# A change to a kernel

A Trainium2 kernel in raw Bass. Each change is traced through the code before it is run; then its result is given, and at the end why.

## The inputs

From the reference program:

~~~python
D_MODEL = 1024
BATCH = 1
SEQ = 256
DEPTH = 1
DEC_BATCH = 8
DEC_SEQ = 8
PAST_LEN = 2048
PAGE_SIZE = 128
HGRN_HEADS = 4
HGRN_DK = 128
HGRN_DV = 128
GLA_HEADS = 4
GLA_DK = 64
GLA_DV = 128
GLA_GATE_RANK = 16
GLA_GATE_NORMALIZER = 16.0
CHUNK = 16
N_EXPERTS = 32
TOP_K = 4
D_FF = D_MODEL
SWIGLU_LIMIT = 7.0
SWIGLU_ALPHA = 1.702
EPS = 1e-6
HK = HGRN_HEADS * HGRN_DK
HV = HGRN_HEADS * HGRN_DV
GK = GLA_HEADS * GLA_DK
GV = GLA_HEADS * GLA_DV
SPLITS = (HK, HK, HV, HV, GK, GK, GV, GLA_GATE_RANK, GV, D_MODEL, D_MODEL)
P_TOTAL = HK + HK + HV + HV + GK + GK + GV + GLA_GATE_RANK + GV + D_MODEL + D_MODEL
kernel_name = "hgrn2_gla_gated_merge_moe_adaln_step"
_drawn_inputs = setup_inputs
def setup_inputs(seed: int = 0) -> dict:
    key = jax.random.key(seed)
    ks = jax.random.split(key, 32)
    def nrm(k, shape, s):
        return jax.random.normal(k, shape, jnp.float32) * s
    D = D_MODEL
    return {
        "x_prompt": nrm(ks[0], (BATCH, SEQ, D), 1.0),
        "x_sample": nrm(ks[1], (DEC_BATCH, DEC_SEQ, D), 1.0),
        "c_prompt": nrm(ks[2], (BATCH, D), 1.0),
        "c_sample": nrm(ks[3], (DEC_BATCH, D), 1.0),
        "state_hgrn": nrm(ks[4], (DEPTH, DEC_BATCH, HGRN_HEADS, HGRN_DK, HGRN_DV), 0.1),
        "state_gla": nrm(ks[5], (DEPTH, DEC_BATCH, GLA_HEADS, GLA_DK, GLA_DV), 0.1),
        "ada_w": nrm(ks[6], (DEPTH, D, 6 * D), 0.5 * D ** -0.5),
        "ada_b": nrm(ks[7], (DEPTH, 6 * D), 0.01),
        "norm1_g": 1.0 + nrm(ks[8], (DEPTH, D), 0.02),
        "norm2_g": 1.0 + nrm(ks[9], (DEPTH, D), 0.02),
        "w_in": nrm(ks[10], (DEPTH, D, P_TOTAL), D ** -0.5),
        "hgrn_lb": 1.0 + nrm(ks[11], (DEPTH + 1, HK), 0.1),
        "hgrn_norm_g": 1.0 + nrm(ks[12], (DEPTH, HGRN_DV), 0.02),
        "gla_gate_w2": nrm(ks[13], (DEPTH, GLA_GATE_RANK, GK), GLA_GATE_RANK ** -0.5),
        "gla_gate_b": nrm(ks[14], (DEPTH, GK), 0.01),
        "gla_norm_g": 1.0 + nrm(ks[15], (DEPTH, GLA_DV), 0.02),
        "w_branch_h": nrm(ks[16], (DEPTH, HV, D), HV ** -0.5),
        "w_branch_g": nrm(ks[17], (DEPTH, GV, D), GV ** -0.5),
        "w_out": nrm(ks[18], (DEPTH, D, D), D ** -0.5),
        "router_w": nrm(ks[19], (DEPTH, D, N_EXPERTS), D ** -0.5),
        "router_b": nrm(ks[20], (DEPTH, N_EXPERTS), 0.01),
        "exp_w_gu": nrm(ks[21], (DEPTH, N_EXPERTS, D, 2 * D_FF), D ** -0.5),
        "exp_b_gu": nrm(ks[22], (DEPTH, N_EXPERTS, 2 * D_FF), 0.01),
        "exp_w_dn": nrm(ks[23], (DEPTH, N_EXPERTS, D_FF, D), D_FF ** -0.5),
        "exp_b_dn": nrm(ks[24], (DEPTH, N_EXPERTS, D), 0.01),
        "final_g": 1.0 + nrm(ks[25], (D,), 0.02),
    }
def setup_inputs(seed=0):
    import zlib
    import numpy as np
    out = dict(_drawn_inputs(seed))
    spreads = {}
    factors = {'norm2_g': 3.266,
     'hgrn_norm_g': 8.0,
     'gla_gate_b': 8.0,
     'gla_norm_g': 8.0,
     'router_b': 5.639,
     'exp_b_gu': 8.0,
     'exp_b_dn': 61.337,
     'final_g': 7.611}
    for name, (base, spread) in spreads.items():
        noise = np.random.default_rng([zlib.crc32(name.encode()), seed]).standard_normal(out[name].shape)
        drawn = base * np.exp(spread * noise) if base else spread * noise
        out[name] = __import__('jax').numpy.asarray(drawn.astype(out[name].dtype))
    for name, factor in factors.items():
        out[name] = (out[name] * factor).astype(out[name].dtype)
    return out
~~~

## The kernel

This version passes the check below. Parts that the changes do not touch are left out, as marked.

~~~python
from contextlib import ExitStack
import numpy as np
import concourse.bass as bass
from concourse import mybir
F32 = mybir.dt.float32
BF16 = mybir.dt.bfloat16
I32 = mybir.dt.int32
ACT = mybir.ActivationFunctionType
ALU = mybir.AluOpType
AX = mybir.AxisListType.X
ds = bass.ds
P = 128
D = 1024
DC = D // P
TP, NSEQ, TSQ = 256, 8, 8
T = TP + NSEQ * TSQ
TILES = [(0, 128), (128, 128), (256, 64)]
NROW = 1 + NSEQ
H = 4
RANK = 16
E = 32
TOPK = 4
CAP = 32
CH = 32
NCH = TP // CH
MAXEXTRA = TOPK * T // CAP
NI = E + MAXEXTRA + 1
# ... lines 28 to 33 left out
NSLOT, SLOT = 12, 2048
NAHEAD = 8
GRP = P // CAP
HALF = D // GRP
LATE0 = 4808
ARENA = 21200
QT = T // 4
REC_BANKS = (0, 1, 2, 3, 4)
CONST_COLS = {}
def _constants():
# ... lines 44 to 57 left out
    first = np.where(t < TP, t % CH == 0, t % TSQ == 0)
# ... lines 59 to 80 left out
GROUPS = [
# ... lines 82 to 96 left out
def _turns():
# ... lines 98 to 103 left out
    first = ["ada1"] + blocks(1) + ["adaT1", "ada2", "adaT2"]
    out += [(n, o, (6 - (len(first) - 1 - i)) % 7) for i, (n, o) in enumerate(owned(first))]
    out += [(n, o, 5 + i % 2) for i, (n, o) in enumerate(owned(sum((FILL[k] for k in FILL if k[0] < 4), [])))]
    out += [(n, o, bank) for (n, o), bank in zip(owned(blocks(4)[:6]), (5, 6, 0, 1, 2, 3))]
    out += [(f"nrm{n}", "v", (4, 0, 1, 2)[n]) for n in range(4)]
    out += [(n, o, bank) for (n, o), bank in zip(owned(blocks(4)[6:]), (5, 6))]
    out += [(n, o, 5 + i % 2) for i, (n, o) in enumerate(owned(sum((FILL[k] for k in FILL if k[0] >= 4), [])))]
    rest = (["mb6", "mb7"] + [f"bh{f}" for f in range(6)] + [f"nrm{n}" for n in range(4, 8)] + ["bh6", "bh7"]
            + [f"bg{f}" for f in range(8)]
            + [f"out{f}" for f in range(4)] + ["lsh"] + [f"out{f}" for f in range(4, 8)])
# ... lines 114 to 120 stand in the diff
def taken_count(n):
    return sum(1 for _, o, _ in TURNS[:n + 1] if o == TURNS[n][1])
def slot_plan():
    plan, used = [], 0
    last = [g[2][-1][0] for g in GROUPS]
# ... lines 126 to 141 left out
TURNOF = 5
assert TURNOF * IT_SLOTS % NRING == 0 and (E - 2) % TURNOF == 0
SLOT0 = NPRE % NSLOT
def build(nc, a):
    ctx = ExitStack()
    with ctx:
# ... lines 148 to 152 left out
        xT = sb("xT", [P, DC, T])
        vtok = sb("vtok", [P, 3, D])
        gates = sb("gates", [P, 2 * H, T])
# ... lines 156 to 160 left out
        itemtab = sb("itemtab", [1, 2 * E + 1], I32)
# ... lines 162 to 178 left out
        assert LATE0 + 5 * SLOT <= spot[0] <= LATE0 + 6 * SLOT
        Sst = early(NCH * P).rearrange("p (c v) -> p c v", c=NCH)
        small = early(2 * T)
        gla = early(6 * T).rearrange("p (a u t) -> p a u t", a=3, u=2)
        early_w = [arena[:, 6 * H * T + m * SLOT:6 * H * T + (m + 1) * SLOT].rearrange("p (k c) -> p k c", k=2) for m in range(2)]
        def late(s):
            return arena[:, LATE0 + s * SLOT:LATE0 + (s + 1) * SLOT]
        cT = Sst[:, 0:1, :].rearrange("p a b -> p (a b)")[:, 0:DC * NROW].rearrange("p (c r) -> p c r", c=DC)
# ... lines 187 to 195 stand in the diff
        HT = H * T
        def units(ap, n):
            return ap.rearrange("p (u t) -> p u t", u=n)
        br = [
            dict(n=4, D=units(cut(0, HT), 4), B=units(cut(HT, HT), 4), q=units(cut(2 * HT, HT), 4),
                 k=units(cut(3 * HT, HT), 4), kd=units(cut(4 * HT, HT), 4), qs=units(cut(5 * HT, HT), 4)),
            dict(n=2, D=gla[:, 0, :, :], B=units(cut(0, 2 * T), 2), q=gla[:, 1, :, :], k=gla[:, 2, :, :],
# ... lines 203 to 209 left out
        def C(name, rows=P):
            at, n = CONST_COLS[name]
            return consts[0:rows, at:at + n]
# ... lines 213 to 222 left out
        SelWT = take(T)
        gtok, h2g = take(HALF), take(HALF)
        gbuf, ubuf, sbuf_, actb = (take(HALF) for _ in range(4))
        OHI, ohi_from = take(NI), take(NI)
        assert off[0] <= 2 * HT
        off[0] = 2 * HT
        bgu = take(1024).bitcast(BF16)
        bdn = take(HALF)
        actT, dng = take(HALF), take(HALF)
        posI = take(3 * NI).rearrange("p (a i) -> p a i", a=3)
        wI = take(3 * NI).rearrange("p (a i) -> p a i", a=3)
# ... lines 234 to 245 stand in the diff
        ngt = rtake(1)
# ... lines 247 to 260 stand in the diff
        slot_landed = [sem(f"slot_landed{n}") for n in range(NSLOT)]
        late_landed = [sem(f"late_landed{n}") for n in range(NAHEAD)]
        slot_used = sem("slot_used")
        turn_filled = sem("turn_filled")
        taken = {"v": sem("turn_taken_by_vector"), "s": sem("turn_taken_by_scalar")}
# ... lines 266 to 284 left out
        prompt_state_out, sample_state_out, y_out = sem("prompt_state_out"), sem("sample_state_out"), sem("y_out")
        norms_done, merged_done, x_updated = sem("norms_done"), sem("merged_done"), sem("x_updated")
        u_scaled, h2_scaled, h2_ready, h2_samples = sem("u_scaled"), sem("h2_scaled"), sem("h2_ready"), sem("h2_samples")
        x2sq_added, r4_ready, logits_scaled, x3_updated = (sem("x2sq_added"), sem("r4_ready"), sem("logits_scaled"),
# ... lines 289 to 292 left out
        comb_ready = sem("comb_ready")
# ... lines 294 to 297 left out
        selw_ready, selw_flipped, selw_copied = sem("selw_ready"), sem("selw_flipped"), sem("selw_copied")
        act_flipped, act_copied, dn_ready, dn_copied = sem("act_flipped"), sem("act_copied"), sem("dn_ready"), sem("dn_copied")
        scattered, summed = sem("scattered"), sem("summed")
        x3sq_ready, ss3_ready, scale3_ready, root3_ready, y_ready = (sem("x3sq_ready"), sem("ss3_ready"), sem("scale3_ready"),
                                                                    sem("root3_ready"), sem("y_ready"))
# ... lines 303 to 311 left out
        def wait_taken(eng, n):
            owner = TURNS[n][1]
            eng.wait_ge(taken[owner], taken_count(n))
        def bank_of(name):
            return banks[TURNS[TURN[name]][2]]
        def wait_filled(eng, name):
            eng.wait_ge(turn_filled, TURN[name] + 1)
# ... lines 319 to 338 left out
        SCATTER = [4, 5, 6, 7, 0, 1, 2, 3]
        FEATURES = [2 * (n % GRP) + n // GRP for n in range(DC)]
        @block.sync
        def _(sp):
# ... lines 343 to 360 left out
            def w_in(gi):
                c0, w, _ = GROUPS[gi]
# ... lines 363 to 366 left out
            sp.dma_start(cT, a["cT"]).then_inc(c_landed, 16)
            for x in range(2):
                sp.dma_start(xT[:, 4 * x:4 * x + 4, :], a["xT"][:, 4 * x:4 * x + 4, :]).then_inc(x_landed[x], 16)
            ada_half(0)
            for s in range(2):
                sp.dma_start(early_w[s], w_first(s)).then_inc(early_landed[s], 16)
# ... lines 373 to 375 left out
            sp.dma_start(consts[:, NFIRST:NCONST], a["consts"][:, NFIRST:NCONST]).then_inc(rest_landed, 16)
# ... lines 377 to 385 left out
            def load(e, s, place):
                w = weight(place, s)
                if s < DC:
                    src = a["exp_w_gu"][0, ds(e, 1), s * P:(s + 1) * P, :].rearrange("a p c -> p (a c)")
                    dst = weight_buffer(w)
                else:
                    k = 2 * (s - DC)
                    src = a["exp_w_dn"][0, ds(e, 1), k * P:(k + 2) * P, :].rearrange("a (p k) c -> p (a k) c", p=P)
                    dst = weight_buffer(w).rearrange("p (k c) -> p k c", k=2)
                sp.dma_start(dst, src).then_inc(weight_landed(w), 16)
            def wait_read(s, last):
                if s == 7:
                    sp.wait_ge(gu_ready, last + 1)
                elif s == 11:
                    sp.wait_ge(dn_ready, last + 1)
                else:
                    sp.wait_ge(slot_used, last * 10 + (USED0 + (s if s < 7 else s - 1) + 1))
            def fetch(at, place):
                e, before_last, last = expert_at(at), last_item(at - 2), last_item(at - 1)
                for s in range(IT_SLOTS):
# ... lines 406 to 409 left out
                    load(e, s, place)
            def expert_at(place):
                at = slice(place + E + 1, place + E + 2) if isinstance(place, int) else ds(place + (E + 1), 1)
                return sp.value_load(itemtab[0:1, at], min_val=0, max_val=E - 1)
            def last_item(e):
                at = slice(e + 1, e + 2) if isinstance(e, int) else ds(e + 1, 1)
                return sp.value_load(itemtab[0:1, at], min_val=1, max_val=NI - 1) - 1
            for s in range(IT_SLOTS):
                wait_slot(NPRE + s)
# ... lines 419 to 434 stand in the diff
                load(1, s, 1)
            with sp.Fori(0, (E - 2) // TURNOF) as turn:
                for x in range(TURNOF):
                    fetch(turn * TURNOF + (2 + x), 2 + x)
            for x in range(4):
                sp.wait_ge(y_ready, x + 1)
                sp.dma_start(a["yT"][:, 2 * x:2 * x + 2, :], xT[:, 2 * x:2 * x + 2, :]).then_inc(y_out, 16)
            sp.wait_ge(y_out, 64)
        @block.gpsimd
        def _(pool):
# ... lines 445 to 459 left out
            for ui, (b, u) in enumerate(UNITS):
                pool.wait_ge(chain_done, ui + 1)
                if b == 0:
                    pool.dma_start(a["hgrn_prompt"][0, 0, u, :, :], Sst[:, NCH - 1, :]).then_inc(prompt_state_out, 16)
                else:
                    for hh in range(2):
                        pool.dma_start(a["gla_prompt"][0, 0, 2 * u + hh, :, :],
                                       Sst[64 * hh:64 * hh + 64, NCH - 1, :]).then_inc(prompt_state_out, 16)
# ... lines 468 to 482 left out
            pool.wait_ge(prompt_state_out, 16 * 4 + 32 * 2)
# ... lines 484 to 492 left out
        def _(pe):
            mm = nc.tensor.matmul
            ident = C("ident")
            slot = [0]
            def open_turn(name):
                n = TURN[name]
                bank = TURNS[n][2]
                last = [m for m in range(n) if TURNS[m][2] == bank]
                if last:
                    wait_taken(pe, last[-1])
                return banks[bank]
# ... lines 504 to 574 left out
            def z_block(name):
# ... lines 576 to 585 left out
                _, c, w = GROUPS[gi][2][names.index(name)]
                s0 = GROUP_SLOT[gi]
                b = open_turn(name)
                for k in range(DC):
# ... lines 590 to 592 left out
                    if name in ("hi2", "gv2"):
                        t0, tn = TILES[2]
# ... lines 595 to 597 left out
                    elif name[:2] in ("hi", "gv"):
                        t0, tn = TILES[int(name[2])]
# ... lines 600 to 623 left out
            def wait_all_turns():
                for o in "vs":
                    pe.wait_ge(taken[o], sum(1 for _, x, _ in TURNS if x == o))
            bATT, bKD, bO, bU = banks[0], banks[1], banks[2], banks[3:5]
            def recurrence(bi):
                pe.wait_ge(ops_ready, bi + 1)
                pe.wait_ge(pads_set, 1)
                for ui, (b, u) in enumerate(UNITS):
# ... lines 632 to 664 left out
                    for (_, _, hh, n, p0, dk) in heads:
# ... lines 666 to 674 left out
                        for s in range(NSEQ):
                            t0 = TP + s * TSQ
# ... lines 677 to 682 left out
                        for x in range(2):
                            r0 = 32 * x
                            last = mm(bU[x][p0:p0 + dk, :], kdtok[r0:r0 + 32, 2, p0:p0 + dk],
                                      vblk[r0:r0 + 32, :, :].rearrange("p a b -> p (a b)"), start=True, stop=True,
                                      tile_position=(r0, p0))
# ... lines 688 to 750 left out
            def quarter_sums(b, src, start, stop):
                for g in range(4):
                    ins = mm(b[CH * g:CH * g + CH, 0:QT], ones[:, 0:CH], src[:, g * QT:(g + 1) * QT], start=start, stop=stop,
                             tile_position=(0, CH * g))
# ... lines 755 to 823 left out
            def part(g):
                return slice(CAP * g, CAP * g + CAP)
# ... lines 826 to 845 left out
            def flip_weights(j):
                pe.wait_ge(selw_ready, j + 1)
                for p, (t0, tn) in enumerate(TILES):
                    last = nc.tensor.transpose(banks[3][:, t0:t0 + tn], SelW[0:tn, p, :], ident[0:tn, 0:tn])
                last.then_inc(selw_flipped, 1)
            def wait_weights(s, place):
                pe.wait_ge(weight_landed(weight(place, s)), weight_count(place, s))
            def item(i, place):
# ... lines 854 to 856 left out
                bias = bgu.rearrange("p (m c) -> p m c", m=2)
                for g in range(GRP):
                    mm(out[part(g), :, :], bsel[0:96, :], bias[0:96, :, columns(g)], start=True, stop=False,
                       tile_position=(0, CAP * g))
                for k in range(DC):
                    wait_weights(k, place)
                    w = weight_buffer(weight(place, k)).rearrange("p (m c) -> p m c", m=2)
                    for g in range(GRP):
                        last = mm(out[part(g), :, :], h2g[:, chunk(k)], w[:, :, columns(g)], start=False, stop=(k == DC - 1),
                                  tile_position=(0, CAP * g))
# ... lines 867 to 869 left out
                pe.wait_ge(selw_copied, i + 1)
# ... lines 871 to 877 left out
                for k in range(DC):
                    if k % 2 == 0:
                        wait_weights(DC + k // 2, place)
# ... lines 881 to 888 left out
                flip_weights(i + 1)
            X = NI
            b = open_turn("count")
            for s in range(3):
                mm(b[0:E, 0:2], sel[:, s, :], ones[:, 0:2], start=(s == 0), stop=False)
            mm(b[0:E, 1:2], C("tie", 1), ones[0:1, 0:1], start=False, stop=False)
# ... lines 895 to 906 stand in the diff
            pe.wait_ge(places_ready, 1)
            b = open_turn("place")
            mm(b[0:E, 0:1], places_upto[0:E, 0, 0:E], nitems[0:E, 0, :], start=True, stop=True)
            mm(b[0:E, 1:2], places_upto[0:E, 0, 1:E + 1], nitems[0:E, 0, :], start=True, stop=True)
# ... lines 911 to 940 stand in the diff
            for x in range(2):
                with pe.Fori(first[x], first[x + 1]) as i:
                    item(i, x)
            for p0 in range(2, E, TURNOF):
                _, n = nc.values_load_multi_w_load_instructions(itemtab[0:1, p0:p0 + TURNOF + 1],
                                                                engines=[mybir.EngineType.PE], min_val=0, max_val=NI - 1)
# ... lines 947 to 949 left out
            count = first_item(E)
            pe.wait_ge(dn_copied, count + 1)
            pe.wait_ge(selw_copied, count + 1)
            pe.wait_ge(h2g_copied, count + 1)
            scatter(count, 0)
            for g in range(GRP):
                last = mm(banks[g][:, 0:T], dng[part(g), P:2 * P], SelWT[part(g), :], start=True, stop=True,
                          tile_position=(CAP * g, 0))
            last.then_inc(scattered, 1)
            for n in range(8):
                pe.wait_ge(x3sq_ready, n + 1)
                last = quarter_sums(banks[SCATTER[0]], hT[:, FEATURES[n], :], n == 0, n == 7)
            last.then_inc(ss3_ready, 1)
# ... lines 963 to 969 stand in the diff
            S = Steps(act, scalar_step)
            A = nc.scalar.activation
            act.dma_start(consts[:, 0:NFIRST], a["consts"][:, 0:NFIRST]).then_inc(consts_landed, 16)
            act.dma_start(vec[:, :], a["vec"]).then_inc(consts_landed, 16)
            act.wait_ge(c_landed, 16)
            A(csig, cT, ACT.Sigmoid).then_inc(csig_ready, 1)
            for x in range(2):
                act.wait_ge(x_landed[x], 16)
                A(hT[:, 4 * x:4 * x + 4, :], xT[:, 4 * x:4 * x + 4, :], ACT.Square, scale=ROOT_SCALE).then_inc(xsq_ready, 1)
            MODS = ["A", "B", "1", "2"]
            def copy_mod(i):
                wait_filled(act, f"ada{MODS[i]}")
                if i:
                    wait_taken(act, TURN[f"adaT{MODS[i - 1]}"])
                w = 256 if i < 2 else 512
                A(modsb[:, 0:w], bank_of(f"ada{MODS[i]}")[:, 0:w], ACT.Copy).then_inc(taken["s"], 1)
            act.wait_ge(consts_landed, 32)
            wait_filled(act, "ss1")
            A(small[:, 0:T], bank_of("ss1")[:, 0:T], ACT.Sqrt, bias=C("eps")).then_inc(taken["s"], 1)
# ... lines 989 to 991 left out
            A(lbt[:, 0:2, :], lbt[:, 0:2, :], ACT.Exp).then_inc(lbexp_ready, 1)
            scratch, sig_names = [0], []
            def sig_scratch(name):
                m = scratch[0]
                wait_filled(act, name)
                if m >= 2:
                    wait_taken(act, TURN[sig_names[m - 2]])
# ... lines 999 to 1001 left out
                A(small[:, (m % 2) * T:(m % 2 + 1) * T], bank_of(name)[:, 0:T], ACT.Sigmoid).then_inc(sig_ready, 1)
# ... lines 1003 to 1005 left out
            for u in range(4):
                wait_filled(act, f"hf{u}")
                A(br[0]["k"][:, u, :], bank_of(f"hf{u}")[:, 0:T], ACT.Sigmoid).then_inc(taken["s"], 1)
            def branch_exps(bi):
                o = br[bi]
                w0 = 3 * bi
                if bi == 0:
                    act.wait_ge(exp_wanted, 1)
                    A(o["D"], o["D"], ACT.Ln).then_inc(exp_ready, 1)
                for j, (dst, sign) in enumerate((("D", 1.0), ("qs", 1.0), ("D", -1.0), ("D", 1.0))):
# ... lines 1016 to 1019 left out
                    A(o[dst], o[src], ACT.Exp, scale=sign).then_inc(exp_ready, 1)
# ... lines 1021 to 1084 left out
            A(small[:, 0:T], small[:, 0:T], ACT.Sqrt).then_inc(root_ready, 1)
            for f in range(DC):
                act.wait_ge(x_updated, f + 1)
                if f >= 3:
                    act.wait_ge(x2sq_added, f - 2)
                A(sq[f % 2 + 1 if f else 0], xT[:, f, :], ACT.Square, scale=ROOT_SCALE).then_inc(x2sq_ready, 1)
                if f == 4:
                    wait_filled(act, "lsh")
                    A(lsh, bank_of("lsh")[0:NROW, 0:E], ACT.Copy).then_inc(taken["s"], 1)
            wait_filled(act, "logits")
            A(logT, bank_of("logits")[0:E, 0:T], ACT.Copy).then_inc(taken["s"], 1)
            wait_filled(act, "ss2")
            A(r4, bank_of("ss2")[:, 0:QT], ACT.Sqrt, bias=C("eps")).then_inc(taken["s"], 1)
            for f in range(DC):
                act.wait_ge(h2_scaled, f // 2 + 1)
                A(hT[:, f, 0:TP], hT[:, f, 0:TP], ACT.Identity, bias=modT[:, 24 + f, 0:1]).then_inc(h2_ready, 1)
            act.wait_ge(rexp_wanted, 1)
            A(comb, comb, ACT.Exp).then_inc(rexp_ready, 1)
            for q in range(2):
                for p, (t0, tn) in enumerate(TILES):
                    wait_filled(act, f"tok{p}{q}")
                    A(h2tok[0:tn, p, q * 512:(q + 1) * 512], bank_of(f"tok{p}{q}")[0:tn, :], ACT.Copy).then_inc(taken["s"], 1)
            def copy_gathered(j):
                act.wait_ge(gathered, j + 1)
                A(gtok, banks[0][:, 0:HALF], ACT.Copy).then_inc(gtok_copied, 1)
            def copy_flipped(j):
                act.wait_ge(gtok_flipped, j + 1)
                A(h2g, banks[0][:, HALF:2 * HALF], ACT.Copy).then_inc(h2g_copied, 1)
            def copy_weights(flips):
                act.wait_ge(selw_flipped, flips)
                A(SelWT, banks[3][:, 0:T], ACT.Copy).then_inc(selw_copied, 1)
            def item(i):
                act.wait_ge(gate_clamped, i + 1)
                A(sbuf_, gbuf, ACT.Sigmoid, scale=ALPHA).then_inc(swish_ready, 1)
                copy_gathered(i + 1)
                act.wait_ge(act_flipped, i + 1)
                A(actT, banks[2][:, 0:HALF], ACT.Copy).then_inc(act_copied, 1)
                copy_flipped(i + 1)
                act.wait_ge(dn_ready, i + 1)
                A(dng, banks[2][:, HALF:2 * HALF], ACT.Copy).then_inc(dn_copied, 1)
# ... lines 1125 to 1129 left out
            A(dng, bdn, ACT.Copy).then_inc(dn_copied, 1)
            wait_taken(act, TURN["place"])
            count = act.value_load(itemtab[0:1, E:E + 1], min_val=E, max_val=NI - 1)
            with act.Fori(0, count) as i:
                item(i)
            for n in range(8):
# ... lines 1136 to 1142 stand in the diff
            step = S.then_wait
            TT, TS, STT = nc.vector.tensor_tensor, nc.vector.tensor_scalar, nc.vector.scalar_tensor_tensor
            nc.vector.memset(ones[:, :], 1.0).then_inc(ones_set, 1)
            step(nc.vector.memset(cpad, 0.0))
            nc.vector.memset(vtok[64:128, 2, :], 0.0)
            dve.wait_ge(csig_ready, 1)
            TT(cpad[:, :, 0:NROW], cT, csig, ALU.mult).then_inc(cond_ready, 1)
            dve.wait_ge(xsq_ready, 1)
            step(TT(hT[:, 0:2, :], hT[:, 0:2, :], hT[:, 2:4, :], ALU.add))
            dve.wait_ge(xsq_ready, 2)
            step(TT(hT[:, 4:6, :], hT[:, 4:6, :], hT[:, 6:8, :], ALU.add))
            TT(hT[:, 0:2, :], hT[:, 0:2, :], hT[:, 4:6, :], ALU.add).then_inc(xsq_summed, 1)
            dve.wait_ge(consts_landed, 32)
            def lower_bounds():
                lb2 = V("lb").rearrange("p (l h) -> p l h", l=2)
                step(TT(lbt[:, 2, :], lb2[:, 0, :], lb2[:, 1, :], ALU.max))
                TT(lbt[:, 0:2, :], lb2, lbt[:, 2:3, :].broadcast_to([P, 2, H]), ALU.subtract).then_inc(lbexp_wanted, 1)
# ... lines 1160 to 1164 left out
            def half_mod_bias(h):
# ... lines 1166 to 1173 left out
                dve.wait_ge(taken["v"], taken_count(TURN[f"adaT{'AB'[h]}"]))
            def add_mod_bias(i):
# ... lines 1176 to 1178 left out
                bias = V("ada_b")[:, 16 * i:16 * i + 16].rearrange("p (g j) -> p j g", j=4).unsqueeze(3)\
                    .broadcast_to([P, 4, 4, NROW])
                TT(o, v, bias, ALU.add).then_inc(taken["v"], 1)
# ... lines 1182 to 1184 left out
            def modulate(gain, shift, ready, first):
                for k0 in range(first, first + 4, 2):
# ... lines 1187 to 1194 left out
                    TT(hs, hs, bs(shift), ALU.add).then_inc(ready, 1)
            r0 = small[:, 0:T]
            wait_taken(dve, TURN["ss1"])
# ... lines 1198 to 1351 left out
            def norm_roots(half):
                dve.wait_ge(o_summed, 4 * half + 4)
                TS(small[:, 0:T], banks[7][:, 0:T], 1.0 / P, EPS, ALU.mult, ALU.add).then_inc(root_wanted, 1)
            def norm_inverse(half):
                dve.wait_ge(root_ready, half + 1)
                nc.vector.reciprocal(small[:, 0:T], small[:, 0:T]).then_inc(norms_done, 1)
            def normalise(half):
                for n in range(4 * half, 4 * half + 4):
                    wait_filled(dve, f"nrm{n}")
                    TT(gates[:, n, :], gates[:, n, :], bank_of(f"nrm{n}")[:, 0:T], ALU.mult).then_inc(taken["v"], 1)
            def merge_first(f):
                wait_filled(dve, f"bh{f}")
                TT(merged[:, f, :], ma[:, f, :], bank_of(f"bh{f}")[:, 0:T], ALU.mult).then_inc(taken["v"], 1)
# ... lines 1365 to 1371 left out
            dve.wait_ge(taken["s"], taken_count(TURN["mb7"]))
# ... lines 1373 to 1379 left out
            for f in range(DC):
                wait_filled(dve, f"bg{f}")
                TT(mb[:, f, :], mb[:, f, :], bank_of(f"bg{f}")[:, 0:T], ALU.mult).then_inc(taken["v"], 1)
                dve.wait_ge(taken["v"], taken_count(TURN[f"bg{f}"]))
                TT(merged[:, f, :], merged[:, f, :], mb[:, f, :], ALU.add).then_inc(merged_done, 1)
            def split_bias(part):
# ... lines 1386 to 1390 left out
                elif part == 2:
                    TS(bgu[32:64, :], bguf[32:64, :], 1.0, None, ALU.mult)
                    step(TS(bgu[64:96, :], bguf[64:96, :], 1.0, None, ALU.mult))
                elif part == 3:
                    step(TT(bguf[64:96, :], bguf[64:96, :], bgu[64:96, :], ALU.subtract))
                    step(TS(bgu[64:96, :], bguf[64:96, :], 1.0, None, ALU.mult))
            for f in range(DC):
                wait_filled(dve, f"out{f}")
# ... lines 1399 to 1408 stand in the diff
                   modT[:, 32 + f, 1:NROW].unsqueeze(2).broadcast_to([P, NSEQ, TSQ]), ALU.mult).then_inc(u_scaled, 1)
                if f >= 2:
                    dve.wait_ge(x2sq_ready, f)
                    if f >= 3:
                        dve.wait_ge(x2sq_added, f - 2)
                    TT(sq[0], sq[0], sq[(f - 1) % 2 + 1], ALU.add).then_inc(x2sq_added, 1)
                if 3 <= f < 7:
                    split_bias(f - 3)
            wait_taken(dve, TURN["ss2"])
            nc.vector.reciprocal(r4, r4).then_inc(r4_ready, 1)
# ... lines 1419 to 1435 left out
            dve.wait_ge(taken["v"], taken_count(TURN["lflip"]))
# ... lines 1437 to 1464 left out
            TS(posm, bank_of("rank")[:, 0:3 * E].rearrange("p (a e) -> p a e", a=3), 1.0, None, ALU.add).then_inc(taken["v"], 1)
            dve.wait_ge(taken["v"], taken_count(TURN["rank"]))
            step(TT(posm, posm, sel, ALU.mult))
            TS(posm, posm, -1.0, None, ALU.add).then_inc(comb_ready, 1)
            dve.wait_ge(comb_ready, 1)
            for p in range(3):
                ins = TS(Sel[:, p, :], C("slot_no")[:, 0:CAP], posm[:, p, 0:1], None, ALU.is_equal)
            ins.then_inc(sel_ready, 1)
            TS(bsel[0:96, :], ones[0:96, 0:CAP], C("first96", 96), None, ALU.mult).then_inc(bsel_ready, 1)
            nc.vector.memset(places_upto[0:E, 0, 0:1], 0.0)
            wait_filled(dve, "count")
            b = bank_of("count")
            TS(smaller[0:E, 0, :], b[0:E, 2:2 + E], b[0:E, 1:2], None, ALU.is_gt).then_inc(keys_compared, 1)
# ... lines 1478 to 1483 stand in the diff
            TS(place_of[0:E, 0, :], b[0:E, 1:97], C("rank_at_col", E), None, ALU.is_equal).then_inc(taken["v"], 1)
            nc.vector.tensor_tensor_scan(places_upto[0:E, 0, 1:E + 1], ones[0:E, 0:E], at_place[0:E, 0, :], 0.0,
                                         ALU.mult, ALU.add).then_inc(places_ready, 1)
            wait_filled(dve, "place")
            b = bank_of("place")
            TS(itemtab[0:1, 0:2 * E + 1], b[0:1, 2:3 + 2 * E], 1.0, None, ALU.mult)
            TS(bounds[0:E, 0, :], b[0:E, 0:2], 1.0, None, ALU.mult).then_inc(taken["v"], 1)
            dve.wait_ge(taken["v"], taken_count(TURN["place"]))
            TT(startrep[0:E, 0, :], bounds[0:E, 0, 0:1].broadcast_to([E, P]), ones[0:E, :], ALU.mult)
# ... lines 1493 to 1501 stand in the diff
            wait_filled(dve, "xitems")
            TS(OHI[0:96, :], bank_of("xitems")[0:96, X:2 * X], 1.0, None, ALU.mult)
            STT(frow[:, 0, :], bank_of("xitems")[:, 0:X], 1.0, C("item_no"), ALU.mult, ALU.subtract).then_inc(taken["v"], 1)
            wait_filled(dve, "xpos")
            dve.wait_ge(taken["v"], taken_count(TURN["xitems"]))
            b = bank_of("xpos")
            STT(posI[:, 0:2, :], frow.broadcast_to([P, 2, X]), float(CAP), b[:, 0:2 * X].rearrange("p (a i) -> p a i", a=2),
                ALU.mult, ALU.add)
            STT(posI[0:64, 2, :], frow[0:64, 0, :], float(CAP), b[0:64, 2 * X:3 * X], ALU.mult, ALU.add)\
                .then_inc(taken["v"], 1)
            wait_filled(dve, "xcomb")
            b = bank_of("xcomb")
            TS(wI[:, 0:2, :], b[:, 0:2 * X].rearrange("p (a i) -> p a i", a=2), 1.0, None, ALU.mult)
            TS(wI[0:64, 2, :], b[0:64, 2 * X:3 * X], 1.0, None, ALU.mult).then_inc(taken["v"], 1)
            dve.wait_ge(taken["v"], taken_count(len(TURNS) - 1))
            nc.vector.memset(yacc[:, :, :], 0.0).then_inc(summed, 1)
            def col(tab, p, j):
                return tab[:, p, j:j + 1] if isinstance(j, int) else tab[:, p, ds(j, 1)]
            def select(j):
                for p in range(3):
                    ins = TS(Sel[:, p, :], C("slot_no")[:, 0:CAP], col(posI, p, j), None, ALU.is_equal)
                ins.then_inc(sel_ready, 1)
            def select_bias(j):
                c = OHI[0:96, j:j + 1] if isinstance(j, int) else OHI[0:96, ds(j, 1)]
                TS(bsel[0:96, :], ones[0:96, 0:CAP], c, None, ALU.mult).then_inc(bsel_ready, 1)
            def add_scattered(i, x):
                dve.wait_ge(scattered, i * 2 + (x + 1))
                acc = yacc[:, :, :].rearrange("p (g x) t -> p g x t", x=2)[:, :, x, :]
                TT(acc, acc, upper[:, :, 0:T], ALU.add).then_inc(summed, 1)
            def item(i):
# ... lines 1532 to 1534 left out
                TS(gbuf, banks[1][:, 0:HALF], LIMIT, None, ALU.min).then_inc(gate_clamped, 1)
# ... lines 1536 to 1547 left out
            count = dve.value_load(itemtab[0:1, E:E + 1], min_val=E, max_val=NI - 1)
# ... lines 1549 to 1553 left out
            dve.wait_ge(summed, count * 2 + 1)
# ... lines 1555 to 1558 left out
            for f in range(DC):
                STT(xT[:, f, 0:TP], yacc[:, f, 0:TP], modT[:, 40 + f, 0:1], xT[:, f, 0:TP], ALU.mult, ALU.add)
            step(TT(xT[:, :, TP:T], xT[:, :, TP:T], yacc[:, :, TP:T], ALU.add))
            for n, f in enumerate(FEATURES):
                dve.wait_ge(scattered, count * 2 + (1 + n // GRP))
                b = banks[SCATTER[n]]
                TT(yacc[:, f, TP:T].rearrange("p (b t) -> p b t", t=TSQ), b[:, TP:T].rearrange("p (b t) -> p b t", t=TSQ),
                   modT[:, 40 + f, 1:NROW].unsqueeze(2).broadcast_to([P, NSEQ, TSQ]), ALU.mult).then_inc(S.sem, 1)
                S.n += 1
                STT(xT[:, f, 0:TP], b[:, 0:TP], modT[:, 40 + f, 0:1], xT[:, f, 0:TP], ALU.mult, ALU.add)
# ... lines 1569 to 1575 stand in the diff
                          V("final")[:, f:f + 1], lower[:, :, 0:QT], ALU.mult, ALU.mult)
                if f % 2:
                    ins.then_inc(y_ready, 1)
def kernel(**inputs):
# ... lines 1580 to 1603 left out
    first = arrays["ada_w"][:, :, 0:SLOT].reshape(1, D, 2, 2, 512).transpose(0, 1, 3, 2, 4).reshape(1, D, SLOT)
# ... lines 1605 to 1619 left out
~~~

## The check

Each version is built for the chip and then run in the instruction-level simulator with its race detector on. The run must end, and the outputs must be finite and agree with the reference within bounds. A version can fail by a data race, a semaphore race, a deadlock, NaN or inf, wrong values, a read of memory that it has not written, or a refusal by the build. The simulator fills memory that was never written with NaN and refuses most reads of bytes that still belong to an earlier tile. The race detector takes semaphore waits and drains, with what follows from them, as order. Queue order serves between TensorE's matmuls and transposes, except in the row-tile case below; on another engine it does not order a compute instruction's write after an earlier compute instruction's read, whatever the distance. It also counts as data races, when nothing orders them, two engines on one PSUM bank and 32-partition quadrant, reads included; two matmuls from different row tiles of one tiling mode into one bank and quadrant; and two Pool instructions in which different Q7 cores both read or both write the same 16 partitions, the cores being counted from each operand's start partition. A wait on an engine's compute instruction covers its earlier compute instructions. Most reads of SBUF or PSUM bytes last written under another tensor's name are refused, padding included.

## Change 1, to the kernel above

~~~diff
--- before.py
+++ after.py
@@ -114,7 +114,7 @@
     out += [(n, o, (5 + i) % 7) for i, (n, o) in enumerate(owned(rest))]
     routing = ["logits", "ss2"] + [f"spread{g}" for g in range(4)] + ["lflip"] + TOK + ["rank"]
     out += [(n, o, bank) for (n, o), bank in zip(owned(routing), (7, 0, 4, 5, 6, 7, 1, 2, 3, 0, 1, 2, 3, 0))]
-    out += list(zip(("count", "order", "place", "posT", "xitems", "xpos", "xcomb"), "vvvvvvv", (4, 7, 5, 6, 7, 4, 5)))
+    out += list(zip(("count", "posT", "order", "place", "xitems", "xpos", "xcomb"), "vvvvvvv", (4, 6, 7, 5, 7, 4, 6)))
     return out
 TURNS = _turns()
 TURN = {name: n for n, (name, _, _) in enumerate(TURNS)}
@@ -187,9 +187,10 @@
         csig = Sst[:, 1:2, :].rearrange("p a b -> p (a b)")[:, 0:DC * NROW].rearrange("p (c r) -> p c r", c=DC)
         cpad = Sst[:, 2:4, :].rearrange("p a b -> p (a b)").rearrange("p (c r) -> p c r", c=DC)
         modsb = gates[:, 4:6, :].rearrange("p a b -> p (a b)")[:, 0:512]
+        tables = gates[:, :, :].rearrange("p a t -> p (a t)")
         rw = Sst[:, 0:2, :].rearrange("p a b -> p (a b)").rearrange("p (c e) -> p c e", c=DC)
         rb = Sst[0:1, 2, 0:E]
-        lsh = Sst[0:NROW, 3, 0:E]
+        lsh = tables[0:NROW, 2 * T:2 * T + E]
         bigv = big
         def cut(at, n):
             return bigv[:, at:at + n]
@@ -234,12 +235,12 @@
         bsel = take(CAP // 2).bitcast(BF16)
         yacc = gates
         h2tok = vtok
-        rt = gla.rearrange("p a b c -> p (a b c)")
-        roff = [0]
+        sq = [tables[:, 2 * T + E + T * i:2 * T + E + T * i + T] for i in range(3)]
+        roff = [5 * T + E]
         def rtake(n, k=3):
             roff[0] += n * k
-            assert roff[0] <= 6 * T
-            return rt[:, roff[0] - n * k:roff[0]].rearrange("p (a e) -> p a e", a=k)
+            assert roff[0] <= 2 * H * T
+            return tables[:, roff[0] - n * k:roff[0]].rearrange("p (a e) -> p a e", a=k)
         Lg, sel, comb, eqm, cum, m1, posm = (rtake(E) for _ in range(7))
         top8 = rtake(8)
         tot = rtake(1)
@@ -247,14 +248,14 @@
         over = rtake(NTHR, 1)
         nitems, bounds = rtake(1, 1), rtake(2, 1)
         smaller, at_place, places_upto = rtake(E, 1), rtake(E, 1), rtake(E + 1, 1)
-        place_of = rtake(96, 1)
-        assert roff[0] <= 3 * T
-        sq = [rt[:, 3 * T + T * i:4 * T + T * i] for i in range(3)]
-        r4 = small[:, 0:QT]
-        posT = small[0:E, 0:T]
-        logT = small[0:E, T:2 * T]
-        startrep = rtake(P, 1)
-        frow = rtake(NI, 1)
+        r4 = tables[:, 0:QT]
+        xsam = tables[:, 0:TP // 4]
+        posT = tables[0:96, 0:P]
+        logT = tables[0:E, T:2 * T]
+        startrep = sq[0][:, 0:P].unsqueeze(1)
+        frow = sq[0][:, P:P + NI].unsqueeze(1)
+        place_of = sq[1][:, 0:96].unsqueeze(1)
+        r4_end = gtok[:, 0:QT]
         lower = ctx.enter_context(nc.psum_tensor("bank0", [P, 4, 512], F32))
         upper = ctx.enter_context(nc.psum_tensor("bank4", [P, 4, 512], F32))
         banks = [lower[:, g, :] for g in range(4)] + [upper[:, g, :] for g in range(4)]
@@ -419,16 +420,15 @@
                 load(0, s, 0)
             sp.wait_ge(merged_done, DC)
             sp.wait_ge(sample_state_out, 16 * 4 + 32 * 2)
-            for s in range(3):
+            sp.wait_ge(prompt_state_out, 16 * 4 + 32 * 2)
+            for s in (0, 1, 2, 6, 7):
                 load(1, s, 1)
             sp.wait_ge(x_updated, DC)
             load(1, 3, 1)
             wait_filled(sp, "tok21")
-            for s in range(4, 6):
+            for s in (4, 5):
                 load(1, s, 1)
-            wait_taken(sp, TURN["xcomb"])
-            for s in range(6, DC):
-                load(1, s, 1)
+            wait_taken(sp, TURN["place"])
             last = last_item(0)
             for s in range(DC, IT_SLOTS):
                 wait_read(s - DC, last)
@@ -895,12 +895,19 @@
             for s in range(3):
                 mm(b[0:E, 2:2 + E], ones[:, 0:E], sel[:, s, :], start=False, stop=False)
             mm(b[0:E, 2:2 + E], ones[0:1, 0:E], C("tie", 1), start=False, stop=True).then_inc(turn_filled, 1)
+            pe.wait_ge(comb_ready, 1)
+            b = open_turn("posT")
+            for p, (t0, tn) in enumerate(TILES):
+                last = mm(b[CAP * p:CAP * p + CAP, 0:tn], posm[0:tn, p, :], ident[0:tn, 0:tn], start=True, stop=True,
+                          tile_position=(0, CAP * p))
+            last.then_inc(turn_filled, 1)
             pe.wait_ge(keys_compared, 1)
             b = open_turn("order")
             mm(b[0:E, 0:1], smaller[0:E, 0, :], ones[0:E, 0:1], start=True, stop=True)
             for g in range(3):
                 last = mm(b[0:E, 1 + g * E:1 + (g + 1) * E], ones[0:E, 0:E], smaller[0:E, 0, :], start=True, stop=True)
             last.then_inc(turn_filled, 1)
+            flip_weights(0)
             wait_taken(pe, TURN["tok21"])
             gather(0)
             pe.wait_ge(nitems_ready, 1)
@@ -911,30 +918,24 @@
             mm(b[0:1, 2:3 + E], nitems[0:E, 0, :], places_upto[0:E, 0, :], start=True, stop=True)
             mm(b[0:1, 3 + E:3 + 2 * E], C("e_col", E), at_place[0:E, 0, :], start=True, stop=True).then_inc(turn_filled, 1)
             flip_gathered(0)
-            wait_taken(pe, TURN["place"])
-            _, first = nc.values_load_multi_w_load_instructions(itemtab[0:1, 0:3], engines=[mybir.EngineType.PE],
-                                                                min_val=0, max_val=NI - 1)
-            pe.wait_ge(comb_ready, 1)
-            b = open_turn("posT")
-            for p, (t0, tn) in enumerate(TILES):
-                last = nc.tensor.transpose(b[0:E, t0:t0 + tn], posm[0:tn, p, :], ident[0:tn, 0:tn])
-            last.then_inc(turn_filled, 1)
-            flip_weights(0)
             pe.wait_ge(ohi_ready, 1)
             b = open_turn("xitems")
             mm(b[0:96, X:2 * X], place_of[0:E, 0, :], ohi_from[0:E, :], start=True, stop=True)
             mm(b[:, 0:X], startrep[0:E, 0, :], ohi_from[0:E, :], start=True, stop=True).then_inc(turn_filled, 1)
+            _, first = nc.values_load_multi_w_load_instructions(itemtab[0:1, 0:3], engines=[mybir.EngineType.PE],
+                                                                min_val=0, max_val=NI - 1)
             wait_taken(pe, TURN["xitems"])
             b = open_turn("xpos")
             for p, (t0, tn) in enumerate(TILES):
-                last = mm(b[0:tn, p * X:(p + 1) * X], posT[:, t0:t0 + tn], OHI[0:E, :], start=True, stop=True)
+                last = mm(b[0:tn, p * X:(p + 1) * X], posT[part(p), 0:tn], OHI[part(p), :], start=True, stop=True,
+                          tile_position=(CAP * p, 0))
             last.then_inc(turn_filled, 1)
             pe.wait_ge(selw_copied, 1)
             b = open_turn("xcomb")
             for p, (t0, tn) in enumerate(TILES):
-                last = mm(b[0:tn, p * X:(p + 1) * X], SelWT[0:E, t0:t0 + tn], OHI[0:E, :], start=True, stop=True)
+                last = mm(b[0:tn, p * X:(p + 1) * X], SelWT[part(p), t0:t0 + tn], OHI[part(p), :], start=True, stop=True,
+                          tile_position=(CAP * p, 0))
             last.then_inc(turn_filled, 1)
-            wait_all_turns()
             def first_item(e):
                 at = slice(e, e + 1) if isinstance(e, int) else ds(e, 1)
                 return pe.value_load(itemtab[0:1, at], min_val=0, max_val=NI - 1)
@@ -963,7 +964,7 @@
             pe.wait_ge(r4_ready, 2)
             for g in range(4):
                 last = mm(lower[:, g, 0:QT], ident[CH * g:CH * g + CH, CH * g:CH * g + 1].broadcast_to([CH, P]),
-                          r4[CH * g:CH * g + CH, :], start=True, stop=True, tile_position=(CH * g, 0))
+                          r4_end[CH * g:CH * g + CH, :], start=True, stop=True, tile_position=(CH * g, 0))
             last.then_inc(scale3_ready, 1)
         @block.scalar
         def _(act):
@@ -1136,7 +1137,7 @@
                 act.wait_ge(x3_updated, n + 1)
                 A(hT[:, FEATURES[n], :], xT[:, FEATURES[n], :], ACT.Square, scale=ROOT_SCALE).then_inc(x3sq_ready, 1)
             act.wait_ge(ss3_ready, 1)
-            A(r4, banks[SCATTER[0]][:, 0:QT], ACT.Sqrt, bias=C("eps")).then_inc(root3_ready, 1)
+            A(r4_end, banks[SCATTER[0]][:, 0:QT], ACT.Sqrt, bias=C("eps")).then_inc(root3_ready, 1)
         @block.vector
         def _(dve):
             S = Steps(dve, vector_step)
@@ -1399,10 +1400,10 @@
                 b = bank_of(f"out{f}")
                 if f:
                     dve.wait_ge(x_updated, f)
-                step(TT(small[:, 0:TP // 4].rearrange("p (b t) -> p b t", t=TSQ), b[:, TP:T].rearrange("p (b t) -> p b t", t=TSQ),
+                step(TT(xsam.rearrange("p (b t) -> p b t", t=TSQ), b[:, TP:T].rearrange("p (b t) -> p b t", t=TSQ),
                         modT[:, 16 + f, 1:NROW].unsqueeze(2).broadcast_to([P, NSEQ, TSQ]), ALU.mult))
                 STT(xT[:, f, 0:TP], b[:, 0:TP], modT[:, 16 + f, 0:1], xT[:, f, 0:TP], ALU.mult, ALU.add).then_inc(taken["v"], 1)
-                TT(xT[:, f, TP:T], xT[:, f, TP:T], small[:, 0:TP // 4], ALU.add).then_inc(x_updated, 1)
+                TT(xT[:, f, TP:T], xT[:, f, TP:T], xsam, ALU.add).then_inc(x_updated, 1)
                 dve.wait_ge(x_updated, f + 1)
                 TS(hT[:, f, 0:TP], xT[:, f, 0:TP], modT[:, 32 + f, 0:1], None, ALU.mult)
                 TT(hT[:, f, TP:T].rearrange("p (b t) -> p b t", t=TSQ), xT[:, f, TP:T].rearrange("p (b t) -> p b t", t=TSQ),
@@ -1478,6 +1479,9 @@
             TS(over[0:E, 0, :], C("thr", E), b[0:E, 0:1], None, ALU.is_lt).then_inc(taken["v"], 1)
             dve.wait_ge(taken["v"], taken_count(TURN["count"]))
             nc.vector.tensor_reduce(nitems[0:E, 0, :], over[0:E, 0, :], AX, ALU.add).then_inc(nitems_ready, 1)
+            wait_filled(dve, "posT")
+            TS(posT[0:64, :], bank_of("posT")[0:64, 0:P], 1.0, None, ALU.mult)
+            TS(posT[64:96, 0:64], bank_of("posT")[64:96, 0:64], 1.0, None, ALU.mult).then_inc(taken["v"], 1)
             wait_filled(dve, "order")
             b = bank_of("order")
             step(TS(at_place[0:E, 0, :], C("rank_at", E), b[0:E, 0:1], None, ALU.is_equal))
@@ -1493,9 +1497,6 @@
             step(TS(ohi_from[0:E, :], C("item_no", E), bounds[0:E, 0, 0:1], None, ALU.is_ge))
             STT(ohi_from[0:E, :], C("item_no", E), bounds[0:E, 0, 1:2], ohi_from[0:E, :], ALU.is_lt, ALU.mult)\
                 .then_inc(ohi_ready, 1)
-            wait_filled(dve, "posT")
-            TS(posT, bank_of("posT")[0:E, 0:T], 1.0, None, ALU.mult).then_inc(taken["v"], 1)
-            dve.wait_ge(comb_ready, 1)
             nc.vector.memset(posI[64:128, 2, :], -1.0)
             nc.vector.memset(wI[64:128, 2, :], 0.0)
             X = NI
@@ -1569,7 +1570,7 @@
                 dve.wait_ge(S.sem, S.base + S.n)
                 TT(xT[:, f, TP:T], xT[:, f, TP:T], yacc[:, f, TP:T], ALU.add).then_inc(x3_updated, 1)
             dve.wait_ge(root3_ready, 1)
-            nc.vector.reciprocal(r4, r4).then_inc(r4_ready, 1)
+            nc.vector.reciprocal(r4_end, r4_end).then_inc(r4_ready, 1)
             dve.wait_ge(scale3_ready, 1)
             for f in range(DC):
                 ins = STT(xT[:, f, :].rearrange("p (g t) -> p g t", g=4), xT[:, f, :].rearrange("p (g t) -> p g t", g=4),
~~~

### Trace

1. Hunks in order.
- Turns: "posT" moves before "order". The banks become count 4, posT 6, order 7, place 5, xitems 7, xpos 4, xcomb 6.
- `tables` is a flat view of `gates` (2560 columns). `lsh` moves into it.
- `sq`, the `rtake` tables, `r4`, `posT`, `logT` and a new `xsam` move into `tables`. `startrep` and `frow` share `sq[0]`, `place_of` is in `sq[1]`, and `r4_end` is in `gtok`.
- Sync queue: a wait on `prompt_state_out` is added, loads 6 and 7 move earlier, and the later wait becomes `place`.
- PE: `posT` is filled by matmuls at column tiles. `flip_weights(0)` moves before the `tok21` wait. `xpos` and `xcomb` gain `tile_position=(CAP * p, 0)`. `wait_all_turns()` goes.
- Scalar and vector: `r4_end`, `xsam`, and an earlier and taller copy of `posT`.

2. Space in `tables`. T=320, so `sq` starts at 2T+E=672 and ends at 5T+E=1632. The seven `rtake(E)` take 672 columns, `top8` 24, `tot` 3 and `ngt` 3, which reaches 2334. After `over` (NTHR columns), the rest is 1+2+32+32+33=100. That gives 2434+NTHR against 2560. The old assertion, 702+NTHR+100+96 <= 960, bounds NTHR at 62, so the sum is at most 2496. The assertion holds.

3. Do the new `gates` users overwrite branch outputs still being read? The first write is `xsam`, after out0 is filled. The turn order puts `bh` and `bg` before `out0` on PE, and PE matmuls complete in program order. `sq` and `lsh` are written after `x_updated` or the filling of `lsh`, both later still. No reader of the old contents remains among the printed lines.

4. Overlaps at column 0: `xsam` (0:64), then `r4` (0:80), then `posT` (0:128 on 96 partitions). ACT writes `r4` after passing `x_updated` 8, which the vector engine raises on its last `xsam` read. The vector write of `posT` follows `wait_filled(dve, "posT")`, and PE fills that turn after the spreads that read `r4`. Both overwrites are ordered.

5. Second lives of `sq`. The vector write to `place_of` follows ss2 being taken, and ss2 is filled after the `x2sq_added` chain. The last vector reads of `sq[1]` and `sq[2]`, and PE's read of `sq[0]`, are inside that chain. `startrep` and `frow` follow as well. The `yacc` memset waits for xcomb to be taken, which is after PE read `posT`, `place_of` and `startrep`. This is sound.

6. `posT` fill. For p=0,1,2 the outputs are partitions 0–31, 32–63 and 64–95 of bank 6, with contraction from row 0 and column tiles 0, 32, 64. The skill page on TensorE takes the column tile from the output's start partition, and these match. Three different quadrants are written, so no quadrant is shared. The vector copy reads `[0:64, 0:128]` and `[64:96, 0:64]`, exactly the filled area. The `rank` step gives `posm` and raises `comb_ready`, which PE awaits. The previous owner of bank 6 is spread2, awaited by `open_turn`.

7. `flip_weights(0)` moved before `wait_taken(pe, TURN["tok21"])`. It transposes into `banks[3][:, 0:T]`. Does anything still use bank 3? The six `TOK` turns take banks 2,3,0,1,2,3, so the last token turn is in bank 3, and ACT reads it with `A(h2tok[0:tn, p, q * 512:...], bank_of(f"tok{p}{q}")...)`. Before the flip, PE waits `selw_ready` 1; to open their banks, "rank" needs only the bank-0 token turn, and posT and order need only spreads. The producer of `selw_ready` is in lines left out. Unless it, or another wait in the lines left out, covers the ACT copy, a matmul write into bank 3 can meet ACT's read. This is a possible race, and the printed lines cannot settle it.

8. `xpos` fill, by hand. `b = open_turn("xpos")` is bank 4, and X=NI=32+40+1=73.
- p=0: `mm(b[0:128, 0:73], posT[0:32, 0:128], OHI[0:32, :], tile_position=(0, 0))`.
- p=1: `mm(b[0:128, 73:146], posT[32:64, 0:128], OHI[32:64, :], tile_position=(32, 0))`.
- p=2: `mm(b[0:64, 146:219], posT[64:96, 0:64], OHI[64:96, :], tile_position=(64, 0))`.

Before the change all three contracted `posT[:, ...]` on partitions 0–31, one row tile. Now the row tiles are 0, 32 and 64.

9. Does anything separate them? p=0 and p=1 have the same shape: K=32, M=128, so one tiling mode. Both write quadrants 0 to 3 of bank 4. They are issued back to back in one Python loop, with no wait between them; only the last carries `turn_filled`. The Trainium skill's PSUM page quotes the vendor that different row tiles cannot access one PSUM bank at the same time, that software must synchronise them, and that the collision raises an error. Disjoint columns do not help, since the hazard is the bank and quadrant. PE queue order is the only order present, and the check excludes it across row tiles. Other row-tiled work in the kernel, at the end and in the scatter, spreads its outputs: the end uses `lower[:, g, 0:QT]` per tile, and the scatter uses `banks[g]`. The new code keeps one bank. The question closes as a race.

10. `xcomb` has the same form: `SelWT[part(p), ...]` and `OHI[part(p), :]` at row tiles 0, 32, 64, all into bank 6. It is a second instance of the same fault.

11. Remaining places. The operands are otherwise legal: `OHI` is written on 0:96 from `place_of`, 96 wide, so each `part(p)` holds data. The `itemtab` load on PE now follows the `ohi_ready` wait, which the vector engine raises after place is taken, so the table is written. With `wait_all_turns()` gone, banks 1 and 2 are covered by the `tok21` wait, since ACT copies the tokens in order. For banks 4–7 the scatter's wait is in lines left out. `r4_end` in `gtok` is written after the last flips, because ACT's `copy_flipped` waits `gtok_flipped` first.

12. Weighing. The memory moves hold up. The row-tile collision in `xpos` (bank 4, p=0 against p=1) is there on every schedule and is repeated in `xcomb`. The bank 3 flip is a further possible race, met earlier in time, and of the same class. The forecast is a data race reported on PSUM, most surely between the first two `xpos` matmuls.

Verdict before the run: it fails with a data race (chance of passing: 4 in 100).

### Result

The version failed with a data race.

~~~text
PsumBankConflict: PSUM bank conflict (core 0): PE WRITE(bank4) and the earlier PE WRITE(bank4) both use PSUM bank 4, partitions 0-31, and nothing orders them: the earlier instruction is PE instruction #986 and engine PE is only synchronized with PE instructions through #985. PSUM collision: two Tensor Engine matmuls from different row tiles (stationary operands at SBUF partitions 0 and 32, tiling mode 32x128) write the same PSUM bank quadrant (partitions 0-127 and 0-127) without ordering. The PE array runs different row tiles of one tiling mode concurrently; on trn2 this is NRT error 1004 (PSUM_COLLISION) at 4 or more fp32 columns per matmul and silently wrong sums at 1-2 columns.
Prior Instruction I-2327 :  PE Matmult wait:S[turn_taken_by_vector]>=62 out=[dt.float32@bank4_set:[[2048, 128], [1, 73]]] in=[dt.float32@arena_set+2336:[[21200, 32], [1, 73]], dt.float32@gates_set:[[2560, 32], [1, 128]]] start_tensor_calc=True stop_tensor_calc=True tile_size=(32, 128) tile_position=(0, 0) 
Current Instruction I-2328 :  PE Matmult out=[dt.float32@bank4_set+73:[[2048, 128], [1, 73]]] in=[dt.float32@arena_set+680736:[[21200, 32], [1, 73]], dt.float32@gates_set+81920:[[2560, 32], [1, 128]]] start_tensor_calc=True stop_tensor_calc=True tile_size=(32, 128) tile_position=(32, 0) 
~~~

## Trying a fix

Steps 8 to 10 found this fault: I-2327 and I-2328 are `xpos` matmuls p=0 and p=1 at row tiles 0 and 32, both writing `bank4`. This repair orders the row tiles by completion, in `xpos` and likewise in `xcomb` on bank 6.

~~~diff
--- before.py
+++ after.py
@@ -293,4 +293,5 @@
         rexp_wanted, rexp_ready = sem("rexp_wanted"), sem("rexp_ready")
         comb_ready = sem("comb_ready")
+        row_tile_done = sem("row_tile_done")
         sel_ready, gathered, gtok_copied = sem("sel_ready"), sem("gathered"), sem("gtok_copied")
         gtok_flipped, h2g_copied = sem("gtok_flipped"), sem("h2g_copied")
@@ -930,4 +931,7 @@
                 last = mm(b[0:tn, p * X:(p + 1) * X], posT[part(p), 0:tn], OHI[part(p), :], start=True, stop=True,
                           tile_position=(CAP * p, 0))
+                if p < 2:
+                    last.then_inc(row_tile_done, 1)
+                    pe.wait_ge(row_tile_done, p + 1)
             last.then_inc(turn_filled, 1)
             pe.wait_ge(selw_copied, 1)
@@ -936,4 +940,7 @@
                 last = mm(b[0:tn, p * X:(p + 1) * X], SelWT[part(p), t0:t0 + tn], OHI[part(p), :], start=True, stop=True,
                           tile_position=(CAP * p, 0))
+                if p < 2:
+                    last.then_inc(row_tile_done, 1)
+                    pe.wait_ge(row_tile_done, p + 3)
             last.then_inc(turn_filled, 1)
             def first_item(e):
~~~

Each row tile now completes before the next one starts, in both fills; the counts 1, 2, 3, 4 rise in program order, so no wait can block and no increment races. The cost is one more semaphore. The bank 3 flip preceded instruction #986 without a report, so it is likely ordered. What remains is a fault hidden later, such as the removed `wait_all_turns()` or the memory moves; a pass is more likely than not. Chance of passing: 82 in 100.

The patched version passed the check.

The run confirms that waits on completion between the row tiles clear the report; the patched version was not run on a chip. The patch cures the fault that the message names, between p=0 and p=1. The matmul p=2 has 64 output partitions where the other two have 128, so it need not share their tiling mode; whether the wait before it is needed was not tested. It gives up the overlap of the row tiles inside `xpos` and `xcomb`, which "The cost is one more semaphore" leaves out. The `xcomb` waits were not tested alone. The forecast's view of the bank 3 flip rested on left-out lines.

## Why change 1 failed

The deciding rule stands in the message and on the Trainium skill's PSUM page: queue order does not separate row tiles of one tiling mode in one bank and quadrant. Before the change, `posT[:, t0:t0 + tn]` and `OHI[0:E, :]` kept the matmuls on rows 0–31, a single row tile, where queue order serves. A chip would be harmed: the page measured error 1004 at four or more fp32 columns, and here there are 73.

The trace in hindsight. Steps 8 and 9 decided it and hold. Step 10's second instance in `xcomb` was not reached by the failing run; the patched version orders it too.

Step 7's doubt, the early `flip_weights(0)` into `banks[3]` beside the last token copy, rested on the left-out producer of `selw_ready`. The patched version keeps that flip before `wait_taken(pe, TURN["tok21"])` and the race detector accepted it, so the checker is satisfied there; the printed lines still do not show the order. Step 11 left the scatter's waits to unseen lines as well; the patched version also lacks `wait_all_turns()` and passes.

To carry over. When matmuls of a loop move from a shared row range to `tile_position` rows that differ per trip, check that the row tiles of one tiling mode write different PSUM banks or quadrants, or that a wait on completion separates them; disjoint columns of one bank and quadrant are not enough.
